# A change to a kernel

A Trainium2 kernel in Tile. Each change is traced through the code before it is run; then its result is given, and at the end why.

## The inputs

From the reference program:

~~~python
D_MODEL = 1024
BATCH = 1
SEQ = 2048
DEPTH = 1
D_INNER = D_MODEL
HEAD_DIM = 64
N_HEADS = D_INNER // HEAD_DIM
N_MIXERS = 2
GRID_W = 64
NA_ROWS = 8
NA_COLS = 16
NA_QBLOCK = 16
NA_KBLOCK = NA_QBLOCK + NA_COLS
DIL_PAIRS = ((128, 1), (512, 4), (2048, 16))
N_DIL_GROUPS = len(DIL_PAIRS)
RMS_EPS = 1e-6
NEG_INF = -1e30
kernel_name = "hybrid_natten_dilated_encoder"
_drawn_inputs = setup_inputs
def setup_inputs(seed: int = 0) -> dict:
    key = jax.random.key(seed)
    ks = jax.random.split(key, 10)
    f32 = jnp.float32
    n_in_a = 4 * D_INNER
    n_in_b = (3 * N_DIL_GROUPS + 1) * D_INNER
    return {
        "x": jax.random.normal(ks[0], (BATCH, SEQ, D_MODEL), f32),
        "norm_0": 1.0 + 0.02 * jax.random.normal(ks[1], (D_MODEL,), f32),
        "w_in_0": jax.random.normal(ks[2], (D_MODEL, n_in_a), f32) * D_MODEL ** -0.5,
        "rpb_0": 0.02 * jax.random.normal(ks[3], (N_HEADS, 2 * NA_ROWS - 1, 2 * NA_COLS - 1), f32),
        "w_out_0": jax.random.normal(ks[4], (D_INNER, D_MODEL), f32) * D_INNER ** -0.5,
        "norm_1": 1.0 + 0.02 * jax.random.normal(ks[5], (D_MODEL,), f32),
        "w_in_1": jax.random.normal(ks[6], (D_MODEL, n_in_b), f32) * D_MODEL ** -0.5,
        "w_out_1": jax.random.normal(ks[7], (D_INNER, D_MODEL), f32) * D_INNER ** -0.5,
        "norm_f": 1.0 + 0.02 * jax.random.normal(ks[8], (D_MODEL,), f32),
    }
def setup_inputs(seed=0):
    import zlib
    import numpy as np
    out = dict(_drawn_inputs(seed))
    spreads = {}
    factors = {'norm_0': 8.0, 'rpb_0': 24.106, 'norm_f': 8.985}
    for name, (base, spread) in spreads.items():
        noise = np.random.default_rng([zlib.crc32(name.encode()), seed]).standard_normal(out[name].shape)
        drawn = base * np.exp(spread * noise) if base else spread * noise
        out[name] = __import__('jax').numpy.asarray(drawn.astype(out[name].dtype))
    for name, factor in factors.items():
        out[name] = (out[name] * factor).astype(out[name].dtype)
    return out
~~~

## The kernel

This version passes the check below. Parts that the changes do not touch are left out, as marked.

~~~python
from contextlib import ExitStack
from types import SimpleNamespace
import numpy as np
import concourse.bass as bass
import concourse.tile as tile
from concourse import mybir
from concourse._compat import with_exitstack
from concourse.masks import make_identity
F32 = mybir.dt.float32
F32R = mybir.dt.float32r
BF16 = mybir.dt.bfloat16
I32 = mybir.dt.int32
AF = mybir.ActivationFunctionType
OP = mybir.AluOpType
PSUM = bass.MemoryType.PSUM
DRAM = bass.MemoryType.DRAM
S, D, H, HD = 2048, 1024, 16, 64
ROWS, GW, KH, KW = 32, 64, 8, 16
NK = D // 128
NU = 4 * D // 256
NP = H // 2
# ... lines 22 to 33 left out
WIDE = [2, 3, 3, 3]
BIAS = [(u1 - u0) * 80 for u0, u1 in TYPE_ROWS]
KINDS = {"q": 0, "k": 4, "v": 8, "g": 12}
def bias_tables(rpb):
    out = []
    for t, (u0, u1) in enumerate(TYPE_ROWS):
        T = (0, 1, 3)[t]
        got = []
        for G in (1, 0):
            qr, col, strip, kr, c = np.ogrid[T * 8:T * 8 + 8, :8, :WIDE[G], T * 8 + u0:T * 8 + u1, :8]
            half = []
            for g in GROUPS[G]:
                qc = g * 8 + col
                kc = (FIRST[g] + strip) * 8 + c
                rs = np.clip(qr - KH // 2, 0, ROWS - KH)
                cs = np.clip(qc - KW // 2, 0, GW - KW)
                ok = (kr >= rs) & (kr < rs + KH) & (kc >= cs) & (kc < cs + KW)
# ... lines 51 to 55 left out
def linear():
    at, n = {}, 0
    for strips in [(0,), (1, 2), (3, 4), (5, 6), (7,)]:
        for s in range(2):
            for strip in strips:
                for g in range(max(strip - 1, 0), min(strip + 2, 8)):
                    at[s, strip, g] = n
                    n += 1
    return at
@with_exitstack
def build(ctx, tc, x, xr, xt, wg, bias, w_out, n0, nf, out):
# ... lines 67 to 81 left out
    one = ctx.enter_context(tc.tile_pool(name="one", bufs=1))
# ... lines 83 to 108 left out
    def bank(n, name):
        return banks.tile([128, n], F32, name=name, tag="bank")
    z = ev([128, 512], BF16, "z")
    nc.vector.memset(z, 0.0)
    zp = bank(512, "zp")
    for _ in range(8):
# ... lines 115 to 138 left out
    def load_item(it):
# ... lines 140 to 144 left out
        elif kind == "w":
# ... lines 146 to 148 left out
    def use_item(it):
# ... lines 150 to 155 left out
        elif kind == "w":
# ... lines 157 to 206 left out
    def spread_rstd(c):
        p = bank(512, "prb")
# ... lines 209 to 227 left out
    for n, (k, j, ph, c) in enumerate(halves):
# ... lines 229 to 232 left out
    items, seen = [], set()
    for n, (k, j, ph, c) in enumerate(halves):
# ... lines 235 to 238 left out
        items += xi + wi
    items += [("o", a, b) for b in range(2) for a in range(NK)]
    AHEAD = 5
    clock = [0.0]
    runs = [0]
# ... lines 244 to 247 left out
    def may_use(it):
        kind, a, b = it
        d = state["done_halves"]
        if kind == "w":
            def tiles_(a, b):
                return (a[0] // 2 * 2, a[1], b) if KINDS["v"] <= a[0] < KINDS["g"] else (*a, b)
            live = {tiles_(*i[1:]) for i in items[:state["used"]] if i[0] == "w" and last_use["w", i[1]] >= d} - freed
            return sum(1 + (KINDS["v"] <= t[0] < KINDS["g"]) for t in live | {tiles_(a, b)}) <= 8
        if kind == "x":
            return sum(last_use["x", i] >= d for i in {i[2] for i in items[:state["used"]] if i[0] == "x"} - {b}) < 2
# ... lines 258 to 260 left out
    def load_ahead():
        while state["loaded"] < min(len(items), state["used"] + AHEAD):
            load_item(items[state["loaded"]])
            state["loaded"] += 1
    quiet = [False]
    def consume(n, asked=False, turn=False):
        for _ in range(n):
# ... lines 268 to 270 left out
            if state["used"] == len(items) or not may_use(items[state["used"]]):
                return
            if attending[0] and now() - asked_at[items[state["used"]]] < 36 and not asked:
                return
            it = items[state["used"]]
            state["used"] += 1
            use_item(it)
    def need(it):
        while it in items[state["used"]:]:
            before = state["used"]
            consume(1, True)
            assert state["used"] > before, (it, items[state["used"]])
# ... lines 283 to 297 left out
    def must(*keys):
        assert all(k in written for k in keys), keys
        for n in range(len(later) - 1, -1, -1):
            if later[n][1] in keys:
                for _ in range(n + 1):
# ... lines 303 to 308 left out
    def give(kind, hp, c, t, bank_=False):
# ... lines 310 to 313 left out
        to, at = (lambda o: lay(kind, o), of(kind, t)) if bank_ else (lambda o: o, t)
        if kind == "g":
            sg = ev([128, 512], F32, "sg")
            nc.scalar.activation(to(sg), at, AF.Tanh, scale=0.5)
            nc.vector.scalar_tensor_tensor(to(sg), to(sg), 1.0, at, op0=OP.add, op1=OP.mult)
            store(("g", hp, c), 12, lambda: nc.sync.dma_start(sgd[hp][:, s], sg))
            return
        if bank_:
            t = ev([128, 512], F32, kind)
            nc.scalar.activation(to(t), at, AF.Copy, scale=HD ** -0.5 if kind == "q" else 1.0)
        elif kind == "q":
            nc.scalar.activation(t, t, AF.Copy, scale=HD ** -0.5)
        store((kind, hp, c), 12, lambda: nc.sync.dma_start((qd if kind == "q" else kd)[hp][:, s], t))
    def group(w, a, c, n):
        p = bank(512, "pp")
# ... lines 329 to 354 left out
    def seven_products(us, c0, X1, also):
# ... lines 356 to 374 left out
        def product(n, P):
            if P in (1, 6, 5):
                B[n, P] = bank(512, "pp")
# ... lines 378 to 425 left out
        def after(n, P, then):
# ... lines 427 to 429 left out
            elif P == 6:
                add(n, "2", 6)
            elif P == 2:
# ... lines 433 to 436 left out
            elif P == 7:
                add(n, "3", 7)
            elif P == 5:
                out_(n, 1, c0 + 1, 5, U[n, "3"], then)
            elif P == 4:
                out_(n, 1, c0, 4, U[n, 1], then)
            elif P == 3:
                out_(n, 0, c0 + 1, 3, U[n, "2"], then)
        def run():
            then = []
            for i, (n, P) in enumerate(seq):
# ... lines 448 to 502 left out
    def load_s(q, *js):
        for j in js:
            if q in vsp:
# ... lines 506 to 508 left out
                for i, t in enumerate(W[q, b]):
# ... lines 510 to 520 left out
    def part_of_values(p, X, P, i):
        o = slice(i * 128, i * 128 + 128)
        for k in range(4):
            x, w = X[uses[P][1]][k], [a[:, k % 2] for a in W[w_of[P][k // 2]]]
            for m, (a, b) in enumerate(((x[0], w[0]), (x[0], w[1]), (x[1], w[0]))):
# ... lines 526 to 528 left out
    def stage_one():
        us = [("k", j) for j in range(4)] + [(k, j) for j in range(4) for k in "qg"]
        X1 = {f: [(xs([128, 512], F32R, "h"), xs([128, 512], F32R, "l")) for _ in range(4)]
              for f in ("B11", "B21", "B22")}
        spot = mkp([128, 3, 512], F32, "spot")
        land = {f: [p([128, n], F32, "land")[:, :512] for _ in range(4)]
                for f, p, n in (("x22", xp, 512), ("x11", vh, 512))}
        land["x12"] = [rbp([128, 512], F32, "land") for _ in range(2)] + [kp([128, 960], F32, "land")[:, :512] for _ in range(2)]
# ... lines 537 to 574 left out
        def value_split(j, f):
            h, l = ev([128, 512], F32R, "vsh"), ev([128, 512], F32R, "vsl")
            split_to(h, l, VS[f], None)
            for i, s in enumerate((h, l)):
# ... lines 579 to 583 left out
        def square_more(m):
            for j, t in enumerate(more_rows.pop(m)):
                square(8 + m, j, t)
        E, C = 6, 42
# ... lines 588 to 601 left out
        def step(i):
# ... lines 603 to 607 left out
            elif P == 1:
# ... lines 609 to 613 left out
        def first_values(k, ts=(0, 1, 2, 3)):
            x = X1["B%d1" % (k // 4 + 1)][k % 4]
            h, l = W[0, k // 2][0][:, k % 2], W[0, k // 2][1][:, k % 2]
            for m, (a, b) in enumerate(((x[0], h), (x[0], l), (x[1], h))):
                for t in ts:
                    if k == 0 and m == 0:
                        ps[t] = bank(512, "pv")
# ... lines 621 to 767 left out
        def ask_pair(a):
            spot = mkp([128, 3, 512], F32, "raw")
            for i, f in enumerate(("A21", "A22", "A11")):
                seven.load(a, f, lambda *_: spot[:, i])
# ... lines 772 to 809 left out
        def load_next(f):
# ... lines 811 to 813 left out
            else:
                L2[f] = [(xp if f == "x21" else vh)([128, 512], F32, "land") for _ in range(4)]
# ... lines 816 to 844 left out
        def late_value(P, i):
            if P in (6, 5):
                VB[P, i] = bank(512, "pv")
# ... lines 848 to 887 left out
    def stage_two():
        x12, x11, x21 = L2["x12"], L2["x11"], L2["x21"]
        x22 = [xp([128, 512], F32, "land") for _ in range(4)]
# ... lines 891 to 897 left out
        def out_rows(k):
            def g():
# ... lines 900 to 902 left out
                else:
                    homes = [rbp([128, 512], F32, "ow") for _ in range(2)]
                homes += [kp([128, 960], F32, "ow")[:, :512] for _ in range(4 - len(homes))]
                for q, (r_, c_) in quarters.items():
# ... lines 907 to 915 left out
        def out_split(k, f):
            def g():
# ... lines 918 to 920 left out
                for i, s in enumerate((h, l)):
# ... lines 922 to 926 left out
        for k in range(4):
            n = 2 * k - 8
            for i, f in enumerate([out_rows(k), None, *o(k, "+1", "=1", "+3", "=3", "+2", "=2", "+4", "=4")]):
                if f:
                    sums_at[n + i // 7, i % 7] = f
        def also(n, i):
            if (n, i) in sums_at:
                sums_at[n, i]()
            if n == 0:
                if i == 0:
                    load_ahead()
                elif i == 1:
# ... lines 939 to 947 left out
        ahead, run, _ = seven_products(units_two, 2, X2, also)
# ... lines 949 to 957 left out
        def values_product(P, i):
            if P in (1, 6, 5):
                B[P, i] = bank(512, "pv")
# ... lines 961 to 967 left out
            elif P == 2:
                evac_v(0, 8 + i, ps)
            elif P == 6:
                U2[i] = ev([128, 512], F32, "u2")
                half(U2[i], ps, U1[i])
            elif P == 7:
                U3[i] = xp([128, 512], F32, "u3")
                half(U3[i], ps, U1[i])
            elif P == 5:
                give_v(1, 12 + i, ps, U3[i])
            elif P == 4:
# ... lines 979 to 1038 left out
        for P in (1, 2, 6, 7, 5, 4, 3):
            for i in range(4):
                values_product(P, i)
                for f, *a in plan[P, i]:
                    f(*a)
        X2["B12"] = X2["T1"]
        for k in range(4):
            hh[k, 2], hl[k, 2] = X2["B11"][k]
            hh[k, 3], hl[k, 3] = X2["B12"][k]
            hh[4 + k, 2], hl[4 + k, 2] = X2["B21"][k]
            hh[4 + k, 3], hl[4 + k, 3] = X2["B22"][k]
        run()
    def projections():
        for n, (kind, j, ph, c) in enumerate(halves):
            state["half"] = n
            w = (KINDS[kind] + j, ph)
            for a in range(2):
                if n == len(halves) - 5 and a == 0:
                    for k in range(RES_EARLY):
                        load_res(*turns_[k])
                if n == len(halves) - 1:
                    if a == 0:
                        load_og(0)
                        load_og(1)
                    else:
                        store(("og0",), 9, lambda: split_og(0))
                consume(1)
                p = yield from group(w, a, c, n)
                state["event"] = clock[0]
                give(kind, 2 * j + a, c, p, True)
            state["done_halves"] = n + 1
    KT, VT, QT, EM, SG = {}, {}, {}, {}, {}
    stored_at = {}
    order = [(p, 0) for p in range(NP)] + [(p, T) for p in range(NP) for T in (1, 2)] + [(p, 3) for p in range(NP)]
    pairs = [(p, T, (h, h + 1)) for p, T in order for h in (0, 2)]
    N = len(pairs)
    lastp = {T: p for p, T in order}
    def slot(T, p):
        return 7 if p == lastp[T] else p - (p > lastp[T])
    def load_k(p, T):
        r0, r1 = KEY_ROWS[T]
        n = (r1 - r0) * GW
        must(*[("k", p, c) for c in range(r0 // 8, (r1 + 7) // 8)])
        def keys():
            t = kp([128, 960], F32, "kt")
            KT[p, T] = t.rearrange("p (r c) -> p r c", c=GW)
            nc.sync.dma_start(t[:, :n], kd[p][:, r0 * GW:r1 * GW])
        return keys
    def load_q(p, T):
        must(("q", p, T))
        def queries():
            QT[p, T] = qp([128, 512], F32, "q")
            nc.sync.dma_start(QT[p, T], qd[p][:, T * 512:T * 512 + 512])
        return queries
    def load_v(p, T):
        r0, r1 = KEY_ROWS[T]
        must(*[("v", p // 4, t) for t in range(r0 // 2, (r1 + 1) // 2)])
        rows = vd[p // 4][p % 4].rearrange("(k s) d -> k s d", s=8)[8 * r0:8 * r1]
        VT[p, T] = t = vp([128, 1024], F32, "vt").rearrange("p (s d) -> p s d", s=8)
        nc.sync.dma_start(t[:8 * (r1 - r0)], rows)
    def load_sg(p, T):
        must(("g", p, T))
        SG[p, T] = sp([128, 512], F32, "sgt")
        nc.sync.dma_start(SG[p, T], sgd[p][:, T * 512:T * 512 + 512])
    def load_bias(p, ty):
        n = (TYPE_ROWS[ty][1] - TYPE_ROWS[ty][0]) * 8
        a = sum(BIAS[:ty])
        fs = []
        for w in (3 * n, 3 * n, 4 * n):
            t = mp([128, 512], F32, "em")[:, :w]
            EM.setdefault((p, ty), []).append(t)
            fs.append(lambda t=t, a=a, w=w: nc.sync.dma_start(t, bias[p, :, a:a + w]))
            a += w
        i0, i1, e = EM[p, ty]
        EM[p, ty] = [[e[:, :2 * n], e[:, 2 * n:]], [i0, i1]]
        return fs
    X, PT, ST = {}, {}, {}
    def score_places(cs, R):
        at = {"order": [(C, s) for C in cs for s in range(2)]}
        if cs[0] == 0 and 5 * R <= 512:
            for s in range(2):
                b = bank(5 * R, f"s{s}")
                at[0, s], at[1, s] = b[:, :2 * R], b[:, 2 * R:]
        else:
            for C, s in at["order"]:
                at[C, s] = bank(R * WIDE[C], f"s{s}")
        return at
    def scores(i, between=None):
        p, T, cs = pairs[i]
        kt, qt = KT[p, T], QT[p, T]
        r0, r1 = KEY_ROWS[T]
        R = (r1 - r0) * 8
        places = score_places(cs, R)
        for C, s in places["order"]:
            for h, g in enumerate(GROUPS[C]):
                c0 = 8 * FIRST[g]
                a = slice(s * 64, s * 64 + 64)
                nc.tensor.matmul(places[C, s][h * 64:h * 64 + 64], qt[a, g * 64:g * 64 + 64],
                                 kt[a, :r1 - r0, c0:c0 + 8 * WIDE[C]].rearrange("p r (s c) -> p s r c", c=8),
                                 start=True, stop=True, skip_group_check=True)
        got = [(C, [places[C, s] for s in range(2)]) for C in cs]
        ST[i] = st = tiny.tile([128, 12], F32, name="st")
        for j, (C, pst) in enumerate(got):
            X[i, C] = [xp([128, 512], F32, f"x{s}")[:, :R * WIDE[C]] for s in range(2)]
            for s in range(2):
                o = 2 * j + s
                nc.vector.tensor_tensor_reduce(X[i, C][s], pst[s], EM[p, ROW_TYPE[T]][C > 0][s], -1.0, 1e38,
                                               OP.add, OP.min, st[:, o:o + 1])
            if between and j == 0:
                between()
            for s in range(2):
                o = 2 * j + s
                nc.scalar.activation(X[i, C][s], X[i, C][s], AF.Exp, bias=st[:, o:o + 1], scale=-1.0,
                                     accum_out=st[:, 4 + o:5 + o])
    def normalise(i, both=False, between=None):
        st = ST.pop(i)
        nc.vector.reciprocal(st[:, 8:12], st[:, 4:8])
        for j, C in enumerate(pairs[i][2]):
            for s in range(2):
                o = 8 + 2 * j + s
                if both and j:
                    nc.vector.tensor_scalar(X[i, C][s], X[i, C][s], st[:, o:o + 1], None, op0=OP.mult)
                else:
                    nc.gpsimd.tensor_scalar(X[i, C][s], X[i, C][s], st[:, o:o + 1], 1.0, op0=OP.mult, op1=OP.mult)
        if between:
            between()
    spots = linear()
    def turns(m):
        p, T = order[m]
        k = 8 * (KEY_ROWS[T][1] - KEY_ROWS[T][0])
        PT[m] = pt([128, 3072], F32, "pta")
        t = PT[m].rearrange("p (n h c) -> p h n c", h=2, c=64)
        ph = {(b, h): bank((512, 512, 384)[b], f"ph{h}") for b in range(3) for h in range(2)}
        left = {(b, h): (8, 8, 6)[b] for b in range(3) for h in range(2)}
        def copy(b, h):
            o, i_ = t[:k, h, b * 8:b * 8 + (8, 8, 6)[b]], ph[b, h][:k].rearrange("p (n c) -> p n c", c=64)
            if h:
                nc.vector.tensor_copy(o, i_)
            else:
                nc.scalar.activation(o, i_, AF.Copy)
        group = {g: C for C in range(4) for g in GROUPS[C]}
        lists = [sorted((group[g] // 2, n, s, strip, g) for (s, strip, g), n in spots.items() if n % 2 == h) for h in range(2)]
        for two in zip(*lists):
            for h, (late_, n, s, strip, g) in enumerate(two):
                q = slice(64 * h, 64 * h + 64)
                b, o = n // 16, n // 2 % 8 * 64
                at = (strip - FIRST[g]) * k
                nc.tensor.transpose(ph[b, h][:k, o:o + 64], X[2 * m + late_, group[g]][s][q, at:at + k], ident[q, q])
                left[b, h] -= 1
            for b, h in sorted(left):
                if left[b, h] == 0:
                    left[b, h] = -1
                    copy(b, h)
    def values(m):
        p, T = order[m]
        k = 8 * (KEY_ROWS[T][1] - KEY_ROWS[T][0])
        o = bank(512, "o")
        vt = VT[p, T]
        t = PT[m]
        for C in range(4):
            X.pop((2 * m + C // 2, C))
        for strip in range(8):
            g0, g1 = max(strip - 1, 0), min(strip + 2, 8)
            for s in range(2):
                n = spots[s, strip, g0]
                nc.tensor.matmul(o[s * 64:s * 64 + 64, g0 * 64:g1 * 64], vt[:k, strip, s * 64:s * 64 + 64],
                                 t[:k, n * 64:(n + g1 - g0) * 64], start=strip == 0, stop=strip == 7, skip_group_check=True)
        del VT[p, T]
        og = ev([128, 512], F32, "og")
        nc.vector.tensor_tensor(og, o, SG.pop((p, T)), OP.mult)
        def keep():
            nc.sync.dma_start(ogd[T][:, :, slot(T, p)], og.rearrange("p (i q) -> p i q", i=4))
            written.add(("og", p, T))
            stored_at[p, T] = clock[0]
        store(("og", p, T), 4, keep)
    late = {}
    def late_loads():
        for j in range(2):
            nc.sync.dma_start(accs[j], bass.AP(tensor=nf.tensor, offset=nf.offset + 512 * j,
                                               ap=[[0, 128], [1, 512]]))
            store(("nf", j), 36, lambda j=j: nc.scalar.activation(accs[j], accs[j], AF.Copy, scale=float(D) ** 0.5 * NF_SCALE))
        late["nf"] = accs
    RES, G, Y = {}, {}, {}
    tiles = S // 128
    def og_ready(n):
        T = n // 4
        return all(("og", p, T) in written and clock[0] - stored_at[p, T] >= 12 for p in range(NP))
    def load_og(n):
        T, i = divmod(n, 4)
        must(*[("og", p, T) for p in range(NP)])
        G[n] = t = wp([128, NK, 128], F32, "ograw")
        nc.sync.dma_start(t, ogd[T][:, i])
    def load_res(n, j):
        RES[n, j] = rbp([128, 512], F32, "xr")
        nc.sync.dma_start(RES[n, j], x[n * 128:n * 128 + 128, 512 * j:512 * j + 512])
    def split_og(n):
        t = G[n]
        state["event"] = clock[0]
        h, l = wp([128, NK, 128], F32R, "gh"), wp([128, NK, 128], F32R, "gl")
        for j in range(2):
            s = slice(4 * j, 4 * j + 4)
            nc.scalar.activation(h[:, s], t[:, s], AF.Copy)
            nc.vector.tensor_tensor(l[:, s], t[:, s], h[:, s].bitcast(F32), OP.subtract)
        G[n] = [(h[:, i], l[:, i]) for i in range(NK)]
    squared = [0]
    def add_rows(n, j, ps):
        xr = RES.pop((n, j))
        state["event"] = clock[0]
        if n not in Y:
            Y[n] = [None, None], tiny.tile([128, 8], F32, name="st3")
        y, st = (raw if j and n < 3 else ev)([128, 512], F32, "y"), Y[n][1]
        Y[n][0][j] = y
        if n == tiles - 1:
            cut = [slice(0, 256), slice(256, 512)] if j else [slice(0, 512)]
            for s in cut:
                nc.vector.tensor_tensor(y[:, s], ps[:, s], xr[:, s], OP.add)
            for k, s in enumerate(cut):
                to = st[:, (j if k == 0 else 5):(j if k == 0 else 5) + 1]
                nc.scalar.activation(xr[:, s], y[:, s], AF.Square, scale=0.5 ** 0.5, accum_out=to)
            if j == 0:
                nc.vector.tensor_scalar(st[:, 6:7], st[:, 0:1], 0.5 * D * EPS, None, op0=OP.add)
                nc.scalar.activation(st[:, 7:8], st[:, 6:7], AF.Sqrt)
            else:
                nc.vector.tensor_scalar(st[:, 7:8], st[:, 1:2], st[:, 6:7], None, op0=OP.add)
            w = ev([128, 512], F32, "yw")
            nc.vector.scalar_tensor_tensor(w, y, 0.5 ** 0.5 / NF_SCALE, late["nf"][j], op0=OP.mult, op1=OP.mult)
            Y[n][0][j] = w
# ... lines 1266 to 1317 left out
    def run_roots(most=99):
        while roots and most and (roots[0][0] <= clock[0] or ended[0]):
            most -= 1
            _, n, root, scale, send = roots.pop(0)
# ... lines 1322 to 1330 left out
    for k, (n, j) in enumerate(turns_):
# ... lines 1332 to 1343 left out
    def outputs():
# ... lines 1345 to 1361 left out
        for k, (n, j) in enumerate(turns_):
# ... lines 1363 to 1369 left out
            p = bank(512, "po")
# ... lines 1371 to 1396 left out
    def land(where, homes):
        for (f, k, i), h in zip(where, homes):
            TF.setdefault(f, [[None, None] for _ in range(4)])[k][i] = h
            nc.sync.dma_start(h.bitcast(F32), wod[f][:, k, i])
    parts7 = [(f, k, i) for f in ("T3", "T1", "T4") for k in range(4) for i in range(2)]
    def land_first():
        spot = mkp([128, 3, 512], F32R, "t")
        land(parts7[:10], [spot[:, i] for i in range(3)] + [kp([128, 960], F32R, "t")[:, :512]] +
             [mp([128, 512], F32R, "t") for _ in range(4)] + [p([128, 512], F32R, "t") for p in (sp, lp)])
    def land_rest():
        land(parts7[10:17], [kp([128, 960], F32R, "t")[:, :512]] + [mp([128, 512], F32R, "t") for _ in range(6)])
# ... lines 1408 to 1443 left out
    def rows_product(m, P):
        n0, n1 = PAIRS[m]
        if P in (1, 6, 5):
            B[m, P] = bank(512, "py")
# ... lines 1448 to 1451 left out
        for k in range(4):
            c = slice(k * 128, k * 128 + 128)
            xh, xl = TF[f][k]
            for i, (a, b) in enumerate(((0, xh), (0, xl), (1, xh))):
# ... lines 1456 to 1463 left out
        elif P == 2:
            add_rows(n0, 0, B[m, 2])
        elif P in (6, 7):
# ... lines 1467 to 1473 left out
        elif P == 5:
            add_rows(n1, 1, B[m, 5])
        elif P == 4:
# ... lines 1477 to 1481 left out
    def rows_by_seven():
        for f, (r, c) in plain_of.items():
# ... lines 1484 to 1511 left out
        for i, s in enumerate(seq):
# ... lines 1513 to 1517 left out
        for i, (m, P) in enumerate(seq):
            rows_product(m, P)
            for d in sorted(todo):
                if d <= i:
                    for f, a in sorted(todo.pop(d), key=lambda e: e[0] is form_rows):
                        f(*a)
    cycles = len(order)
# ... lines 1525 to 1553 left out
    def later_loads(fs, lag, step):
        for k, f in enumerate(fs):
# ... lines 1556 to 1559 left out
    def begin(m):
        all_loads()
        quiet[0] = False
        if m >= 1:
            later_loads([lambda: load_sg(*order[m - 1])], 1, 0)
# ... lines 1565 to 1569 left out
        if m < cycles:
            later_loads([lambda: load_v(*order[m])], 4, 0)
        if m + 1 < cycles:
            nx = order[m + 1]
# ... lines 1574 to 1579 left out
    for m in range(cycles + 1):
# ... lines 1581 to 1583 left out
        if m:
# ... lines 1585 to 1594 left out
            for k in range(3):
                if m == 1 and k == 2:
                    pass
                elif a > 12 or not any(due_here) and (k < 1 or k < 2 and m > 8 and m % 2 == 0):
# ... lines 1599 to 1602 left out
                    elif a < 12 and m % 2 == 0 and len(items) - state["used"] == 8:
# ... lines 1604 to 1638 left out
def kernel(**inputs):
# ... lines 1640 to 1658 left out
    args = [nc.dram_tensor(f"in_{n}_dram", a.shape, mybir.dt.from_np(a.dtype), kind="ExternalInput").ap()
            for n, a in arrays.items()]
# ... lines 1661 to 1663 left out
    r = _run(nc, [{f"in_{n}_dram": a for n, a in arrays.items()}], core_ids=[0])
    y = r.results[0]["out_0_dram"].reshape(4, 8, 8, 8, D).transpose(0, 2, 1, 3, 4)
    return np.ascontiguousarray(y).reshape(1, S, D)
~~~

## The check

Each version is built for the chip and then run in the instruction-level simulator with its race detector on. The run must end, and the outputs must be finite and agree with the reference within bounds. A version can fail by a data race, a semaphore race, a deadlock, NaN or inf, wrong values, a read of memory that it has not written, or a refusal by the build. The simulator fills memory that was never written with NaN and refuses most reads of bytes that still belong to an earlier tile. Tile gives a tile its slot at its first write; tiles of one tag take their slots in the order in which the code first writes them, while other ready work may be reordered; a deadlock over slots is found when the kernel is built.

## Change 1, to the kernel above

~~~diff
--- before.py
+++ after.py
@@ -1119,6 +1119,13 @@
             for s in range(2):
                 b = bank(5 * R, f"s{s}")
                 at[0, s], at[1, s] = b[:, :2 * R], b[:, 2 * R:]
+        elif cs[0] == 0:
+            b = bank(4 * R, "s")
+            at[0, 0] = b[:, :2 * R]
+            at[1, 1] = bank(3 * R, "s1")
+            at[1, 0] = bank(3 * R, "s0")
+            at[0, 1] = b[:, 2 * R:]
+            at["order"] = [(0, 0), (1, 1), (1, 0), (0, 1)]
         else:
             for C, s in at["order"]:
                 at[C, s] = bank(R * WIDE[C], f"s{s}")
~~~

### Trace

1. The diff has one hunk, in `score_places`. It adds a middle branch for `cs[0] == 0` when `5 * R > 512`. The branch allocates three tiles of tag "bank": `b` with 4R columns, "s1" with 3R and "s0" with 3R. `at[0, 0]` and `at[0, 1]` become the two halves of `b`, and `at["order"]` becomes (0,0), (1,1), (1,0), (0,1). The `else` branch used four banks for this case.

2. Which pairs enter the branch? `KEY_ROWS` is not printed. The mask `rs = np.clip(qr - KH // 2, 0, ROWS - KH)` gives keys 0..10 for T=0, so 11 rows and R=88 if the table is exact. For T=1 it gives 4..18, which is 15 rows and R=120, matching the 960-column `kt`. T=2 also has 15 rows. T=3 gives 20..31, which is 12 rows and R=96. The totals 5R are 440, 600, 600 and 480, so only T=1 and T=2 with `cs == (0, 1)` take the new lines. Pairs with `cs == (2, 3)` still go to `else`.

3. Do the sizes and indices fit? With R=120, `b` is 480 fp32, or 1920 bytes of a 2048-byte bank. "s1" and "s0" are 360 columns, or 1440 bytes. `WIDE[0]` is 2, so each half of `b` is 240 columns, and a matmul output there is 15 x 2 x 8 = 240. `WIDE[1]` is 3, and 15 x 3 x 8 = 360. Every shape agrees, and no output crosses a bank.

4. Are all four places defined and read under the right name? `places["order"]` holds each (C, s) once. `got = [(C, [places[C, s] for s in range(2)]) for C in cs]` reads by key, so the swapped order does not exchange heads. Operands come from `a = slice(s * 64, s * 64 + 64)` and the bias from `[C > 0][s]`, all keyed by the same pair. Both `h` values write 64 partitions each, so all 128 partitions are written before the DVE reduction.

5. Could slots deadlock? First writes run `b` at (0,0), "s1" at (1,1), "s0" at (1,0), then `b` again. No call here waits for a reader halfway: all eight matmuls precede the first `tensor_tensor_reduce`. Three live banks replace four, so demand falls. `between()` runs after both `j == 0` reductions are issued, as before. No new wait cycle appears.

6. Does sharing `b` harm accumulation? Each matmul has `start=True, stop=True`. The second start in the bank clears written-bits over the bank's quadrants but not data, as the Trainium skill's PSUM page states. Nothing later adds to (0,0)'s columns, so its sums remain. Only values are read by the VectorE.

7. Can PE and VectorE meet in `b`? The reduction of (0,0) follows (0,1) in code, and same-bank accesses of two engines on one tile are serialised. That closes the cross-engine case.

8. Can two PE writes meet in `b`? (0,0) reads partitions 0-63 and (0,1) reads 64-127, so they are different row tiles with the same output partitions. The PSUM page warns that such concurrent writes to one bank and quadrant collide, disjoint columns included. Queue order alone is not a general answer, and the earlier packed branch kept one `s` per bank.

9. Hand run of the PE queue, two matmuls per entry: (0,0) rows 0-63 to `b`; (1,1) rows 64-127 to "s1"; (1,0) rows 0-63 to "s0"; (0,1) rows 64-127 to `b`. Adjacent entries of different row tiles therefore hit different banks. (1,0) uses the very array tiles that (0,0) used, at h=0 and h=1, so it cannot stream there until (0,0) has streamed. The TensorE page says matmuls start and end in program order, so (0,1) starts after (1,0) has started, and thus after (0,0) has left its tiles. A drain remainder of (0,0) is the only possible overlap, and the 360-column entries sit between. The skill does not give a drain figure for 64-row tiles, so this closes by the order of line `at["order"] = [(0, 0), (1, 1), (1, 0), (0, 1)]`, with some residue.

10. What of the next use of these banks by another row tile? A new tile takes a slot only after release, which follows the VectorE reads of finished matmuls. That is ordered.

11. Weighing: shapes, keys, slots and written-bits all close. The riskiest access is (0,1)'s write into `b` after (0,0) from the other row tile. The reordered list puts a same-row-tile matmul between them. The forecast is a pass, with a PSUM conflict reported as a race as the main alternative.

Verdict before the run: it passes the check (chance of passing: 62 in 100).

### Result

The version failed with a data race.

~~~text
PsumBankConflict: PSUM bank conflict (core 0): PE WRITE(s_6638) and the earlier PE WRITE(s_6638) both use PSUM bank 2, partitions 0-31, and nothing orders them: the earlier instruction is PE instruction #3228 and engine PE is only synchronized with PE instructions through #3207. PSUM collision: two Tensor Engine matmuls from different row tiles (stationary operands at SBUF partitions 0 and 64, tiling mode 64x64) write the same PSUM bank quadrant (partitions 0-63 and 0-63) without ordering. The PE array runs different row tiles of one tiling mode concurrently; on trn2 this is NRT error 1004 (PSUM_COLLISION) at 4 or more fp32 columns per matmul and silently wrong sums at 1-2 columns.
Prior Instruction I-6641 :  PE Matmult wait:S[DVE_49]>=820 out=[dt.float32@s_6638_set:[[480, 64], [1, 240]]] in=[dt.float32@kt_6406_set:[[960, 64], [8, 2], [64, 15], [1, 8]], dt.float32@q_6391_set:[[512, 64], [1, 64]]] start_tensor_calc=True stop_tensor_calc=True tile_size=(64, 64) tile_position=(0, 0) 
Current Instruction I-6647 :  PE Matmult out=[dt.float32@s_6638_set+240:[[480, 64], [1, 240]]] in=[dt.float32@kt_6406_set+61440:[[960, 64], [8, 2], [64, 15], [1, 8]], dt.float32@q_6391_set+32768:[[512, 64], [1, 64]]] start_tensor_calc=True stop_tensor_calc=True tile_size=(64, 64) tile_position=(64, 0) 
~~~

## Trying a fix

Step 8 found it: I-6641 at partition 0 and I-6647 at 64 share s_6638, bank 2. Step 9's queue order gives no synchronisation: PE #3228 is beyond #3207. Packed places need a wait, so the (0, 0) reduction moves ahead of the (0, 1) matmuls; repacking 240 with 360 exceeds 512.

~~~diff
--- before.py
+++ after.py
@@ -1127,4 +1127,5 @@
             at[0, 1] = b[:, 2 * R:]
             at["order"] = [(0, 0), (1, 1), (1, 0), (0, 1)]
+            at["early"] = {(0, 1): (0, 0)}
         else:
             for C, s in at["order"]:
@@ -1137,5 +1138,14 @@
         R = (r1 - r0) * 8
         places = score_places(cs, R)
+        early = places.get("early", {})
+        ST[i] = st = tiny.tile([128, 12], F32, name="st")
+        def reduce(C, s):
+            o = 2 * cs.index(C) + s
+            X.setdefault((i, C), []).append(xp([128, 512], F32, f"x{s}")[:, :R * WIDE[C]])
+            nc.vector.tensor_tensor_reduce(X[i, C][s], places[C, s], EM[p, ROW_TYPE[T]][C > 0][s], -1.0, 1e38,
+                                           OP.add, OP.min, st[:, o:o + 1])
         for C, s in places["order"]:
+            if (C, s) in early:
+                reduce(*early[C, s])
             for h, g in enumerate(GROUPS[C]):
                 c0 = 8 * FIRST[g]
@@ -1144,12 +1154,8 @@
                                  kt[a, :r1 - r0, c0:c0 + 8 * WIDE[C]].rearrange("p r (s c) -> p s r c", c=8),
                                  start=True, stop=True, skip_group_check=True)
-        got = [(C, [places[C, s] for s in range(2)]) for C in cs]
-        ST[i] = st = tiny.tile([128, 12], F32, name="st")
-        for j, (C, pst) in enumerate(got):
-            X[i, C] = [xp([128, 512], F32, f"x{s}")[:, :R * WIDE[C]] for s in range(2)]
+        for j, C in enumerate(cs):
             for s in range(2):
-                o = 2 * j + s
-                nc.vector.tensor_tensor_reduce(X[i, C][s], pst[s], EM[p, ROW_TYPE[T]][C > 0][s], -1.0, 1e38,
-                                               OP.add, OP.min, st[:, o:o + 1])
+                if (C, s) not in early.values():
+                    reduce(C, s)
             if between and j == 0:
                 between()
~~~

The VectorE reduction waits for both (0, 0) matmuls, and Tile serialises it with the following TensorE writes in `b`, even at disjoint columns. That supplies the missing chain. Three banks remain, and first writes of `x0`, `x1` and `st` keep their order. The early reduction needs only earlier-issued inputs, so a slot deadlock is unlikely. The main risk is that the wait shifts scheduling around left-out pool uses. Chance of passing: 85 in 100.

The patched version passed the check.

The run confirms that the wait answers the reported conflict and that the build found no slot deadlock; the patched version was not run on a chip. The patch cures the fault: the `(0, 1)` matmuls now wait for the VectorE read of `(0, 0)`, itself after its matmuls. All three banks stay. Against the four banks of the `else` branch, the possible overlap of the `(0, 0)` reduction with the `(0, 1)` matmuls is given up; change 1 had already lost it, since both use `b`. `(1, 1)` and `(1, 0)` need no such wait.

## Why change 1 failed

The deciding rule is in the Trainium skill's PSUM page: different row tiles may not write one bank and quadrant at the same time, even in disjoint columns, and software has to order them. Before the change the `else` branch gave each (C, s) its own bank through `bank(R * WIDE[C], f"s{s}")`, so no bank held both row tiles.

On a chip the outcome is unclear (not run). A real overlap is error 1004, but the TensorE page says matmuls start and end in program order, and (1,0) reuses the array tiles of (0,0), so an overlap may not happen.

The trace in hindsight. Step 9 went wrong. Step 8 had named the collision and said queue order is no general answer; step 9 then took a same-row-tile matmul in between as enough. Nothing in the failing `scores` makes the (0,1) matmuls wait for the (0,0) matmuls to finish. Step 7 had the means at hand: accesses of two engines to one bank of a tile are serialised. Placed between the two writes, as in the patched version, the (0,0) reduction orders them; placed after both, it could not. Step 11 inherited the error. The arithmetic of steps 2 and 3 holds.

To carry over. When a change packs PSUM outputs into one bank, check the SBUF start partition of each matmul's operands: different row tiles of one tiling mode sharing a bank and quadrant need a real wait or an explicit drain between them, such as the wait that comes with another engine's read of the first output placed before the second write. Interleaving other matmuls in the queue did not satisfy the check.
